# A change to a kernel

A Trainium2 kernel in raw Bass. Each change is traced through the code before it is run; then its result is given, and at the end why.

## The inputs

From the reference program:

~~~python
D_MODEL = 1024
BATCH = 1
SEQ = 256
DEPTH = 2
ATTN_HEADS = 16
HEAD_DIM = 64
ATTN_WIDTH = ATTN_HEADS * HEAD_DIM
IDX_HEADS = 8
IDX_DIM = 64
IDX_SCALE = (IDX_HEADS ** -0.5) * (IDX_DIM ** -0.5)
TOPK_MAX = 256
Q_BLOCK = 128
ROPE_THETA = 10000.0
D_INNER = 2 * D_MODEL
SSM_HEAD_DIM = 64
SSM_HEADS = D_INNER // SSM_HEAD_DIM
SSM_GROUPS = 4
HEADS_PER_GROUP = SSM_HEADS // SSM_GROUPS
D_STATE = 128
SSM_CONV = 4
SSM_CHUNK = 256
XBC_WIDTH = D_INNER + 2 * SSM_GROUPS * D_STATE
D_FF = 2816
FFN_CONV = 3
EPS = 1e-6
SPLITS = (ATTN_WIDTH, ATTN_WIDTH, ATTN_WIDTH, IDX_HEADS * IDX_DIM, IDX_DIM, IDX_HEADS,
          D_INNER, XBC_WIDTH, SSM_HEADS, D_MODEL, D_MODEL)
IN_WIDTH = sum(SPLITS)
SPLIT_POINTS = tuple(int(v) for v in np.cumsum(SPLITS)[:-1])
DEPTH_2 = 1
N_HEADS = D_MODEL // HEAD_DIM
N_MOBA = N_HEADS // 4
N_FOX = (N_HEADS - N_MOBA) // 2
N_DIL = N_HEADS - N_MOBA - N_FOX
N_ALIBI = N_MOBA + N_DIL
MOBA_BLOCK = 256
MOBA_TOPK = 3
MOBA_QCHUNK = 32
def setup_inputs(seed=0):
    out = dict(first_inputs(seed))
    for name, value in second_inputs(seed + 1).items():
        if name != "x":
            out[name + "_2"] = value
    return out
def setup_inputs(seed=0):
    import zlib
    import numpy as np
    out = dict(_drawn_inputs(seed))
    spreads = {}
    factors = {'q_norm_g': 7.449,
     'k_norm_g': 7.283,
     'ssm_conv_b': 8.0,
     'd_skip': 3.242,
     'ffn_conv_b': 8.0,
     'attn_norm_2': 2.978,
     'q_gain_2': 6.313,
     'k_gain_2': 6.254,
     'out_gain_2': 4.468,
     'mlp_norm_2': 3.542}
    for name, (base, spread) in spreads.items():
        noise = np.random.default_rng([zlib.crc32(name.encode()), seed]).standard_normal(out[name].shape)
        drawn = base * np.exp(spread * noise) if base else spread * noise
        out[name] = __import__('jax').numpy.asarray(drawn.astype(out[name].dtype))
    for name, factor in factors.items():
        out[name] = (out[name] * factor).astype(out[name].dtype)
    return out
~~~

## The kernel

This version passes the check below. Parts that the changes do not touch are left out, as marked.

~~~python
import math
from contextlib import ExitStack
import numpy as np
import concourse.bass as bass
from concourse import mybir
ds = bass.ds
P = 128
SEQ, D, DEPTH = 256, 1024, 2
TT = SEQ // P
KT = D // P
HEADS, HD = 16, 64
IDX_HEADS = 8
# ... lines 13 to 16 left out
SSM_HEADS, SSM_GROUPS, D_STATE = D_INNER // HD, 4, 128
XBC_TILES = (D_INNER + 2 * SSM_GROUPS * D_STATE) // P
# ... lines 19 to 23 left out
SCALE = HD ** -0.5
NEG = -1e30
PICKED = -3e38
CW = 3 * P
# ... lines 28 to 81 left out
CONST_PARTS = [("ident", P), ("causal", CW), ("inv", HD // 2)]
CST = {}
# ... lines 84 to 86 left out
    _at += _w
CST_W = _at
PRM2_W = 3 * KT + 1
class Banks:
    def __init__(self, new_bank, new_sem, name, per_layer):
        self.bank = [new_bank(f"{name}_bank{b}") for b in range(2)]
        self.full = [new_sem(f"{name}_full{b}") for b in range(2)]
        self.read = [new_sem(f"{name}_read{b}") for b in range(2)]
        self.per_layer = per_layer
    def use(self, l, i):
        b = i % 2
        return b, l * ((self.per_layer + 1 - b) // 2) + i // 2
def build(nc, x_t, c_col, pos, consts, alibi, params, b_ada, params2, rows2, w_ada0, w_ada, stream, out):
    f32, f32r, bf16, i32 = mybir.dt.float32, mybir.dt.float32r, mybir.dt.bfloat16, mybir.dt.int32
    ALU, ACT, AX = mybir.AluOpType, mybir.ActivationFunctionType, mybir.AxisListType
    ctx = ExitStack()
    with ctx:
        def sb(name, shape, dt=f32):
            return ctx.enter_context(nc.sbuf_tensor(name, shape, dt))
        def sem(name):
            return ctx.enter_context(nc.semaphore(name))
        w_raw = sb("w_raw", [P, RING, CHUNK])
        w_hi = sb("w_hi", [P, RING, CHUNK], f32r)
        w_lo = sb("w_lo", [P, RING, CHUNK], f32r)
        XT = sb("residual", [P, KT, SEQ])
        ada_w = sb("ada_w", [P, 2, KT * P])
        CB = sb("c_dot_b", [P, SSM_GROUPS, CW])
        ada_acc = sb("ada_acc", [P, 2, D])
        cst = sb("consts_sb", [P, CST_W])
        prm = sb("params_sb", [P, PRM_W])
        prm2 = sb("params2_sb", [P, PRM2_W])
# ... lines 118 to 125 stand in the diff
        pos_f = sb("pos_f", [P, TT])
        sc_tab = sb("sin_cos", [P, 2, TT, 32])
        rt = sb("rope_tables", [P, 4, TT, 32])
        rs = sb("rstd_row", [P, 2, SEQ])
        probs = sb("probs", [P, 2, CW])
        probsT = sb("probsT", [P, 2, CW])
        keep_bias = sb("keep_bias", [P, CW])
        work = sb("work", [P, 4, 512])
        small = sb("small", [P, 256])
        root = sb("head_root", [P, 3, 32])
        neg_max = sb("neg_max", [P, HEADS, TT])
        q_scale = sb("q_scale", [P, HEADS, TT])
        row_sum = sb("row_sum", [P, HEADS, TT])
        table = sb("table", [P, 1])
        row_inv = sb("row_inv", [P, HEADS, TT])
        iw = sb("idx_w", [P, TT, IDX_HEADS])
        dt_s = sb("dt", [P, TT, 32])
        neg_cs = sb("neg_cs", [P, TT, 32])
        a_row = work[0:32, 2, 0:SEQ]
        cs_row = sb("cs_row", [P, SEQ])
        cs_split = sb("cs_split", [P, SEQ], f32r)
        pick = sb("pick", [P, 32], f32r)
        conv = sb("conv", [P, 2, 512])
        rope_work = conv[:].rearrange("p a (b n) -> p (a b) n", b=2)
        q_squares = work[:, 2:4, 0:SEQ]
        def overlay(*sets):
            out, widest, top = [], 0, None
            for parts in sets:
                with ExitStack() as st:
                    row = []
                    total = 0
                    for name, shape, dt in parts:
                        row.append(st.enter_context(nc.sbuf_tensor(name, shape, dt)))
                        total += int(np.prod(shape[1:])) * 4
                    out.append(row)
                    if total > widest:
                        widest = total
            ctx.enter_context(nc.sbuf_tensor("region_" + sets[0][0][0], [P, widest // 4], f32))
# ... lines 164 to 166 left out
        region = overlay(
            [("qkv", [P, 3, TT, D], f32),
             ("iq", [P, TT, 512], f32), ("iqT", [P, 4, SEQ], f32), ("ik", [P, TT, P], f32), ("ikT", [P, SEQ], f32),
             ("idx_relu", [P, 2, CW], f32), ("idx_score", [P, CW], f32), ("idx_left", [P, CW], f32),
# ... lines 171 to 176 left out
            [("pad_c", [P, 40 * SEQ], f32), ("alibi_sb", [P, 10, CW], f32), ("g_fox", [P, 3, SEQ], f32)],
# ... lines 178 to 184 left out
        ident = cst[:, slice(*CST["ident"])]
# ... lines 186 to 190 left out
        def bank(name):
            return ctx.enter_context(nc.psum_tensor(name, [P, 512], f32))
        gemm = [bank("gemm_bank0"), bank("gemm_bank1")]
        gemm_read = [sem("gemm_read0"), sem("gemm_read1")]
        S = Banks(bank, sem, "score", 60)
        T = Banks(bank, sem, "turn", 45)
        O = Banks(bank, sem, "outp", 22)
        mod_ps = S.bank[1][:, CW:CW + 2 * KT]
# ... lines 199 to 217 left out
        set_up, c_ready, sin_arg, sin_done = sem("set_up"), sem("c_ready"), sem("sin_arg"), sem("sin_done")
# ... lines 219 to 223 left out
        decay_done, qk_reduced = sem("decay_done"), sem("qk_reduced")
# ... lines 225 to 279 left out
        def _(sp):
# ... lines 281 to 295 left out
            sp.dma_start(keep_bias[:, 0:P], consts[:, CST_W:CST_W + P]).then_inc(in_full, 16)
# ... lines 297 to 350 left out
        def _(act):
# ... lines 352 to 378 left out
            def h_high(l, which, bias):
                n = 2 * l + which
                for kt in range(KT):
                    act.wait_ge(h_scaled, n * KT + kt + 1)
                    if bias is None:
                        A(HH[:, kt, :], sq[:, kt, :], ACT.Copy).then_inc(h_hi_ready, 1)
                    else:
                        A(HH[:, kt, :], sq[:, kt, :], ACT.Identity, bias=bias[:, kt:kt + 1]).then_inc(h_hi_ready, 1)
            def norm(l, which, bias):
                sum_root(l, which)
                h_high(l, which, bias)
# ... lines 390 to 411 left out
            def head_exp(l, h):
                b = h % 2
                act.wait_ge(max_ready, l * HEADS + h + 1)
                A(probs[:, b, 0:P], probs[:, b, 0:P], ACT.Exp, scale=-1.0, bias=neg_max[:, h, 0:1], accum_out=row_sum[:, h, 0:1])
                A(probs[:, b, P:CW], probs[:, b, P:CW], ACT.Exp, scale=-1.0, bias=neg_max[:, h, 1:2],
# ... lines 417 to 450 left out
                b, k = O.use(DEPTH, O2_AT + r)
                act.wait_ge(o_full, 6 * DEPTH + 2 + r)
                A(work[:, r, :], O.bank[b][:], ACT.Square).then_inc(o_squared, 1)
                A(o_raw[:, 2 * r:2 * r + 2, :], O.bank[b][:].rearrange("p (k t) -> p k t", k=2), ACT.Copy).then_inc(O.read[b], 1)
            def value_evac(u):
                j = u - V_V
                bank_u, read = unit_done(DEPTH, u)
                A(qkv[:, 2, :, 256 * j:256 * j + 256], bank_u[:].rearrange("p (t n) -> p t n", t=TT), ACT.Copy).then_inc(read, 1)
            def gate_evac(u):
                bank_u, read = unit_done(DEPTH, u)
                if u == V_GA:
                    A(g_fox[:, 0:2, :], bank_u[:].rearrange("p (k t) -> p k t", k=2), ACT.Tanh, scale=0.5).then_inc(read, 1)
                else:
                    A(g_fox[:, 2, :], bank_u[:, 0:SEQ], ACT.Tanh, scale=0.5).then_inc(read, 1)
            def heads_root(l, i):
                act.wait_ge(qk_sum, DEPTH + i + 1)
                A(root[:, i, :], small[:, 64 + 32 * i:96 + 32 * i], ACT.Abs_reciprocal_sqrt).then_inc(qk_root, 1)
            def span_first(n, at, spans):
                act.wait_ge(span_mean, n + 1)
                a, e = spans
                A(span_root[:, a:e, :], S.bank[at][:, 0:(e - a) * SEQ].rearrange("p (k t) -> p k t", k=e - a),
                  ACT.Abs_reciprocal_sqrt).then_inc(span_guess, 1)
            def o2_high(kt):
                act.wait_ge(o_scaled, kt + 1)
                A(OTH[:, kt, :], o_raw[:, kt, :], ACT.Copy, scale=0.5 if 2 <= kt < 5 else 1.0).then_inc(oT_hi_ready, 1)
            def y_high(l, f0, f1):
                if f0 == 4:
                    act.wait_ge(chunk_done, unit_end(l, U_SO - 1))
                for f in range(f0, f1):
                    act.wait_ge(y_scaled, l * 16 + f + 1)
                    A(y_halves(f)[0], zg[:, f, :], ACT.Copy).then_inc(y_hi, 1)
# ... lines 482 to 489 stand in the diff
                A(dst[:, 2 * r:2 * r + 2, :], T.bank[b][:], ACT.Copy).then_inc(T.read[b], 1)
            def turn_evac(l, h, t0):
                b, k = T.use(l, t0 + h)
                act.wait_ge(T.full[b], k + 1)
                A(probsT[:, h % 2, :], T.bank[b][:, 0:CW], ACT.Copy).then_inc(T.read[b], 1)
            def square_y(l, f):
                act.wait_ge(y_gated, l * 16 + f + 1)
                if f % 4 == 0 and f:
                    b, k = T.use(l, T_SUM[f // 4 - 1])
                    act.wait_ge(T.full[b], k + 1)
                A(work[:, f % 4, SEQ:2 * SEQ], zg[:, f, :], ACT.Square).then_inc(y_sq, 1)
            def o_high(l, t0, r):
                b, k = T.use(l, t0 + r)
                act.wait_ge(T.full[b], k + 1)
                A(OTH[:, 2 * r:2 * r + 2, :], T.bank[b][:], ACT.Copy).then_inc(oT_hi_ready, 1)
            act.wait_ge(c_full, 16)
            A(small[:, 0:KT], c_act[:], ACT.Tanh, scale=0.5).then_inc(c_ready, 1)
            act.wait_ge(x_full, 16)
            for j in range(4):
                square(j)
            act.wait_ge(sin_arg, 1)
            A(sc_tab[:], sc_tab[:], ACT.Sin).then_inc(sin_done, 1)
            sum_root(0, 0)
            for g in range(RING):
                high(g)
            act.wait_ge(shift_ready, 1)
            h_high(0, 0, mod[:, 0, 0:KT])
            for l in range(DEPTH):
                if l:
                    norm(l, 0, mod[:, l, 0:KT])
                ahead(l, ORDER[0:6])
                act.wait_ge(sp_in, l + 1)
                A(small[:, 0:64], small[:, 0:64], ACT.Exp).then_inc(sp_exp, 1)
                A(small[:, 128:160], prm[:, slice(*PRM["alog"])], ACT.Exp).then_inc(sp_exp, 1)
# ... lines 524 to 529 left out
                for i in range(12):
# ... lines 531 to 535 left out
                    for j in range(2):
                        t = 2 * v + j
                        A(conv[:, i % 2, j * SEQ:(j + 1) * SEQ], bank_u[:, j * SEQ:(j + 1) * SEQ], ACT.Identity,
                          scale=col("convw", 3 * XBC_TILES + t), bias=col("convb", t)).then_inc(conv_first, 1)
                    if i:
                        conv_silu(i - 1)
                    if 2 <= i < 6:
                        for h in range(2 * i - 4, 2 * i - 2):
                            b, k = S.use(l, S_IDX + h)
                            act.wait_ge(S.full[b], k + 1)
                            if h >= 2:
                                act.wait_ge(relu_used, l * IDX_HEADS + h - 1)
                            A(idx_relu[:, h % 2, :], S.bank[b][:, 0:CW], ACT.Relu).then_inc(S.read[b], 1)
# ... lines 549 to 558 left out
                def late_unit(u):
# ... lines 560 to 563 left out
                    else:
                        j = 2 * ((u - U_GA) % 4)
                        A(gates[:, (u - U_GA) // 4, j:j + 2, :], bank_u[:].rearrange("p (k t) -> p k t", k=2), ACT.Tanh,
                          scale=0.5).then_inc(read, 1)
# ... lines 568 to 613 left out
                def mix_high(j):
                    act.wait_ge(mix_ready, l * 4 + j + 1)
                    A(HH[:, 2 * j:2 * j + 2, :], gates[:, 0, 2 * j:2 * j + 2, :], ACT.Copy, scale=0.5).then_inc(mix_hi, 1)
# ... lines 617 to 634 left out
                for u in range(U_UP, U_DN):
# ... lines 636 to 641 left out
                    for j in range(2):
                        t = j * FT + i
                        a = A(conv[:, i % 2, j * SEQ:(j + 1) * SEQ], bank_u[:, j * SEQ:(j + 1) * SEQ], ACT.Identity,
                              scale=col("ffnw", 2 * 2 * FT + t), bias=col("ffnb", t))
# ... lines 646 to 656 left out
            for u in range(0, V_V):
                ahead(l, crossed(u)[0:3] if u == 0 else crossed(u - 1)[3:] if u == 1 else parts(u, u + 1))
                if u == V_GB:
                    heads_root(l, 0)
                    act.wait_ge(sp_in, l + 1)
                    A(softplus_in[:], softplus_in[:], ACT.Exp).then_inc(sp_exp, 1)
# ... lines 663 to 674 left out
            A(table[:], ones[:, 0:1], ACT.Exp)
# ... lines 676 to 694 left out
            for u in range(V_UP, V_DN):
# ... lines 696 to 701 left out
                A(conv[:, i % 2, :], gemm[u % 2][:], ACT.Relu).then_inc(up_first, 1)
# ... lines 703 to 707 left out
        def _(dve):
            V = nc.vector
            def stt(out, in0, scalar, in1, op0, op1):
                return V.scalar_tensor_tensor(out=out, in0=in0, scalar=scalar, in1=in1, op0=op0, op1=op1)
            def mods(a, n, ps):
                V.tensor_tensor(mod_flat[:, a:a + n], ps, bada[:, a:a + n], ALU.add)
            def ada(i):
# ... lines 715 to 720 left out
                else:
                    dve.drain()
                    stt(acc, ada_w[:, i % 2, :], c_act[:, k:k + 1], acc, ALU.mult, ALU.add).then_inc(ada_used, 1)
            def rsqrt(r, v, w):
                stt(w, r, -0.5, r, ALU.mult, ALU.mult)
# ... lines 726 to 728 left out
                ins = stt(r, w, 1.5, r, ALU.add, ALU.mult)
# ... lines 730 to 735 left out
            def newton(l, i):
                b, k = O.use(l, i)
                m, r = O.bank[b][:, 0:SEQ], rs[:, 0, :]
                stt(m, m, -0.5, r, ALU.mult, ALU.mult)
# ... lines 740 to 742 left out
                stt(m, m, 1.5, r, ALU.add, ALU.mult)
                dve.drain()
            def by_root(l, i, kt):
                b, k = O.use(l, i)
                ins = stt(sq[:, kt, :], XT[:, kt, :], gain[:, kt:kt + 1], O.bank[b][:, 0:SEQ], ALU.mult, ALU.mult)
# ... lines 748 to 750 left out
            def norm(l, which, g_col, scale_col, shift):
# ... lines 752 to 754 left out
                else:
                    stt(gain[:], scale_col, 1.0, g_col, ALU.add, ALU.mult)
# ... lines 757 to 762 left out
                def low(kt):
# ... lines 764 to 766 left out
                    else:
                        stt(HL[:, kt, :], sq[:, kt, :], shift[:, kt:kt + 1], HH[:, kt, :].bitcast(f32),
# ... lines 769 to 810 left out
            def softplus_series(z, z2, s):
                V.tensor_scalar(s, z2, 1.0 / 17, None, ALU.mult)
                for d in (15, 13, 11, 9, 7, 5, 3):
                    dve.drain()
                    stt(s, s, 1.0 / d, z2, ALU.add, ALU.mult)
                dve.drain()
                stt(s, s, 1.0, z, ALU.add, ALU.mult)
            def softplus_join(x, s):
                V.tensor_scalar(x, x, 0.0, None, ALU.max)
                dve.drain()
                stt(x, s, 2.0, x, ALU.mult, ALU.add)
# ... lines 822 to 830 left out
            def attention(l, bias_of, between):
                s0, t0, o0 = (S_AT, T_AT, O_AT) if l < DEPTH else (S2_AT, T2_AT, O2_AT)
                def turn_evac(h):
                    b, k = T.use(l, t0 + h)
                    dve.wait_ge(T.full[b], k + 1)
                    V.tensor_copy(probsT[:, h % 2, :], T.bank[b][:, 0:CW]).then_inc(T.read[b], 1)
                def normalise(q4):
# ... lines 838 to 842 left out
                    for tt in range(TT):
                        o = O.bank[b][:].rearrange("p (h t d) -> p h t d", h=4, t=TT)[:, :, tt, :]
                        ins = V.tensor_tensor(o_mix[:, tt, 64 * h0:64 * h0 + 256].rearrange("p (h d) -> p h d", d=HD), o,
                                              row_inv[:, h0:h0 + 4, tt].unsqueeze(2).to_broadcast([P, 4, HD]), ALU.mult)
                    ins.then_inc(O.read[b], 1)
                    dve.drain().then_inc(o_ready, 1)
                def divided(h):
# ... lines 850 to 852 left out
                    for a, e, tt in ((0, P, 0), (P, CW, 1)):
                        p = probs[:, h % 2, a:e]
                        ins = V.tensor_scalar(p, p, row_inv[:, h, tt:tt + 1], None, ALU.mult)
                    ins.then_inc(probs_ready, 1)
                def head_max(h):
                    b, k = S.use(l, s0 + h)
                    dve.wait_ge(S.full[b], k + 1)
# ... lines 860 to 862 left out
                    if l < DEPTH and h in (2, 12):
                        mods(ada_column(6 * l + 1 + h // 12), KT, S.bank[b][:, CW:CW + KT])
                    bias = bias_of(h)
                    for a, e, tt in ((0, P, 0), (P, CW, 1)):
                        scale = q_scale[:, h, tt:tt + 1] if l < DEPTH else -SCALE
                        ins = V.tensor_tensor_reduce(out=probs[:, h % 2, a:e], in0=S.bank[b][:, a:e], in1=bias[:, a:e], scale=scale,
                                                     scalar=-PICKED, op0=ALU.add, op1=ALU.min, accum_out=neg_max[:, h, tt:tt + 1])
                    ins.then_inc(S.read[b], 1)
# ... lines 871 to 884 left out
                    normalise(3)
                    for r in range(3):
                        o_low(l, T_OT, r)
                    between(HEADS // 2)
                    o_low(l, T_OT, 3)
            def o_low(l, t0, r):
                b, k = T.use(l, t0 + r)
                dve.wait_ge(oT_hi_ready, l * 4 + r + 1)
                V.tensor_tensor(OTL[:, 2 * r:2 * r + 2, :], T.bank[b][:].rearrange("p (k t) -> p k t", k=2),
                                OTH[:, 2 * r:2 * r + 2, :].bitcast(f32), ALU.subtract).then_inc(T.read[b], 1)
            def mix_down(l, j):
                dve.wait_ge(mix_hi, l * 4 + j + 1)
                stt(HL[:, 2 * j:2 * j + 2, :], gates[:, 0, 2 * j:2 * j + 2, :], 0.5,
                    HH[:, 2 * j:2 * j + 2, :].bitcast(f32), ALU.mult, ALU.subtract).then_inc(mix_low, 1)
            def squares_added(n, j):
                dve.wait_ge(sq_ready, 4 * n + j)
                a, b = sq[:, 0:2, :], sq[:, 2 * j - 2:2 * j, :]
                ins = V.tensor_tensor(a, a, b, ALU.add)
                if j == 3:
                    ins.then_inc(sq_summed, 1)
                else:
                    dve.drain()
            def add_to_x(l, o, j, g_col):
                b, k = gemm_use(l, o)
                for i in range(2):
                    g = 1.0 if g_col is None else g_col[:, 2 * j + i:2 * j + i + 1]
                    ins = stt(XT[:, 2 * j + i, :], gemm[b][:, i * SEQ:(i + 1) * SEQ], g, XT[:, 2 * j + i, :], ALU.mult, ALU.add)
                ins.then_inc(gemm_read[b], 1)
            V.memset(ones[:], 1.0)
            V.memset(cs_row[:], 0.0)
            dve.wait_ge(c_ready, 1)
            stt(small[:, 0:KT], small[:, 0:KT], 1.0, c_act[:], ALU.add, ALU.mult)
# ... lines 917 to 927 stand in the diff
            ang, turns = work[:, 0, 0:64], work[:, 1, 0:64]
            for tt in range(TT):
                V.tensor_scalar(ang[:, 32 * tt:32 * tt + 32], inv_freq, pos_f[:, tt:tt + 1], None, ALU.mult)
            magic = 1.5 * 2.0 ** 23
            for i, shift in ((0, 0.0), (1, 0.25)):
                r = sc_tab[:, i].rearrange("p t e -> p (t e)")
                dve.drain()
                V.tensor_scalar(turns, ang, 1.0 / (2 * math.pi), shift, ALU.mult, ALU.add)
                dve.drain()
                V.tensor_scalar(turns, turns, magic, None, ALU.add)
                dve.drain()
                V.tensor_scalar(turns, turns, magic, None, ALU.subtract)
                dve.drain()
                stt(r, turns, -two_pi[0], ang, ALU.mult, ALU.add)
                for part in two_pi[1:]:
                    dve.drain()
                    stt(r, turns, -part, r, ALU.mult, ALU.add)
                dve.drain()
                V.tensor_scalar(r, r, i * math.pi / 2, 3.1415925, ALU.add, ALU.min)
                dve.drain()
                V.tensor_scalar(r, r, -3.1415925, None, ALU.max)
            dve.drain().then_inc(sin_arg, 1)
            def first_rows(v, tiles):
                acc = ada_acc[:, v, :]
                for k in tiles:
                    dve.wait_ge(first_full[KT * v + k], 16)
                    dve.drain()
                    if k == (SHIFT_COLUMNS if v else 0):
                        ins = V.tensor_scalar(acc, ada_first[:, KT * v + k, :], c_act[:, k:k + 1], None, ALU.mult)
                    else:
                        ins = stt(acc, ada_first[:, KT * v + k, :], c_act[:, k:k + 1], acc, ALU.mult, ALU.add)
                    ins.then_inc(first_used, 1)
            def first_norm():
# ... lines 961 to 971 left out
                stt(gain[:], mod[:, 0, 8:16], 1.0, col("norm1", 0, KT), ALU.add, ALU.mult)
# ... lines 973 to 975 left out
                def low(kt):
                    dve.wait_ge(h_hi_ready, kt + 1)
                    stt(HL[:, kt, :], sq[:, kt, :], mod[:, 0, kt:kt + 1], HH[:, kt, :].bitcast(f32), ALU.add, ALU.subtract
# ... lines 979 to 988 left out
            for l in range(DEPTH):
# ... lines 990 to 1011 left out
                stt(small[:, 0:64], d2, -1.0, d2, ALU.mult, ALU.min).then_inc(sp_in, 1)
# ... lines 1013 to 1016 left out
                def conv_taps(i):
# ... lines 1018 to 1020 left out
                    for d in range(1, SSM_CONV):
                        if d > 1:
                            dve.drain()
                        for j in range(2):
                            o = j * SEQ
                            c = conv[:, i % 2, o + d:o + SEQ]
                            ins = stt(c, gemm[b][:, o:o + SEQ - d], col("convw", (3 - d) * XBC_TILES + 2 * v + j), c, ALU.mult, ALU.add)
# ... lines 1028 to 1034 left out
                def idx_scores(heads):
                    for h in heads:
                        b, k = S.use(l, S_IDX + h)
                        dve.wait_ge(S.read[b], k + 1)
                        for a, e, tt in ((0, P, 0), (P, CW, 1)):
                            if h == 0:
                                ins = V.tensor_scalar(idx_score[:, a:e], idx_relu[:, 0, a:e], iw[:, tt, 0:1], None, ALU.mult)
                            else:
                                ins = stt(idx_score[:, a:e], idx_relu[:, h % 2, a:e], iw[:, tt, h:h + 1], idx_score[:, a:e],
                                          ALU.mult, ALU.add)
                        ins.then_inc(relu_used, 1)
                        dve.drain()
                    if heads[-1] == IDX_HEADS - 1:
                        stt(idx_score[:], idx_score[:], IDX_SCALE, causal, ALU.mult, ALU.add)
                def running_sum():
                    b, k = T.use(l, T_A)
                    dve.wait_ge(T.full[b], k + 1)
                    V.tensor_copy(a_row, T.bank[b][0:32, 0:SEQ]).then_inc(T.read[b], 1)
                    dve.drain()
                    V.tensor_tensor_scan(out=cs_row[0:32, :], data0=ones[0:32, 0:1].to_broadcast([32, SEQ]), data1=a_row, initial=0.0,
                                         op0=ALU.mult, op1=ALU.add)
                    dve.drain()
                    V.tensor_copy(cs_split[0:32, :], cs_row[0:32, :])
                    dve.drain()
                    V.tensor_tensor(cs_split[32:64, :], cs_row[0:32, :], cs_split[0:32, :].bitcast(f32), ALU.subtract
                                    ).then_inc(cs_ready, 1)
                def top_eight(i):
                    src = idx_left if i else idx_score
                    dve.drain()
                    for a, e, tt in ((0, P, 0), (P, CW, 1)):
                        V.max(small[:, 224 + 8 * tt:232 + 8 * tt], src[:, a:e])
                    dve.drain()
                    for a, e, tt in ((0, P, 0), (P, CW, 1)):
                        V.match_replace(out=idx_left[:, a:e], in_to_replace=small[:, 224 + 8 * tt:232 + 8 * tt], in_values=src[:, a:e],
                                        imm_value=PICKED)
# ... lines 1070 to 1076 stand in the diff
                    h0 = 16 * hf + 4 * r
                    for tt in range(TT):
                        ins = V.tensor_tensor(xdt[:, tt, 256 * r:256 * r + 256].rearrange("p (h d) -> p h d", d=HD),
                                              T.bank[b][:, 256 * tt:256 * tt + 256].rearrange("p (h d) -> p h d", d=HD),
                                              dt_s[:, tt, h0:h0 + 4].unsqueeze(2).to_broadcast([P, 4, HD]), ALU.mult)
                    ins.then_inc(T.read[b], 1)
                for i in range(12):
                    conv_taps(i)
                    if i < 2:
                        idx_turned((0, 1) if i == 0 else (2,))
                    if i == 1:
                        dve.wait_ge(sp_exp, 2 * l + 2)
                        softplus(d2, small[:, 0:64], small[:, 160:224], work[:, 3, 0:64], O.bank[1][:, 0:64])
                        V.scalar_tensor_tensor(out=small[:, 0:64].rearrange("p (t h) -> p t h", t=TT), in0=dt_s[:], scalar=-1.0,
                                               in1=bc3(small[:, 128:160], 32, TT), op0=ALU.mult, op1=ALU.mult).then_inc(a_ready, 1)
                    elif 3 <= i < 6:
                        idx_scores((2 * i - 6, 2 * i - 5))
                    elif i in (6, 7):
                        idx_scores((i,))
                    elif i >= 8:
                        if i > 8:
                            top_eight(i - 9)
                        group_product(i - 8)
                        if i == 8:
                            running_sum()
                for i in range(8):
                    if i < 5:
                        top_eight(3 + i)
                    if i == 4:
                        dve.drain()
                        V.tensor_scalar(keep_bias[:], idx_left[:], -2e38, NEG, ALU.is_gt, ALU.mult)
                        dve.drain()
                        V.tensor_tensor(keep_bias[:], keep_bias[:], causal, ALU.add)
# ... lines 1110 to 1115 stand in the diff
                    if 3 <= i < 7:
                        x_by_dt(0, i - 3)
                    if i == 7:
                        tables(PRM["qg"][0])
                    ada(ada_tile(l, "scan", i))
                def decayed(h):
                    return probs[:, h % 2, :] if h % 4 < 2 else probsT[:, h % 2, :]
                def decay(h):
                    b, k = S.use(l, S_SSM + h)
                    n = l * 32 + h
                    dve.wait_ge(decay_done, n + 1)
                    if n >= 4:
                        dve.wait_ge(y_done, n - n % 2 - 2)
                    V.tensor_tensor(decayed(h), S.bank[b][:, 0:CW], CB[:, h // 8, :], ALU.mult).then_inc(S.read[b], 1)
                    dve.drain().then_inc(g_ready, 1)
                def y_gate(f):
                    b, k = O.use(l, O_Y + f)
                    dve.wait_ge(y_done, l * 32 + 2 * f + 2)
                    if f == 2:
                        mods(ada_column(6 * l), KT, O.bank[b][:, SEQ:SEQ + KT])
                    y = O.bank[b][:, 0:SEQ]
                    stt(y, xs[:, f, :], col("skip", f), y, ALU.mult, ALU.add)
                    dve.drain()
                    V.tensor_tensor(zg[:, f, :], y, zg[:, f, :], ALU.mult).then_inc(y_gated, 1)
                    dve.drain().then_inc(O.read[b], 1)
                def token_unit(u):
                    i, j = (u - U_Q) // 4, (u - U_Q) % 4
                    bank_u, read = unit_done(l, u)
                    src = by_head(bank_u[:].rearrange("p (t n) -> p t n", t=TT))
                    dve.wait_ge(qk_squared, l * 8 + u - U_Q + 1)
                    ins, views = rope_products(src, 4, [rt[:, q] for q in range(4)], rope_work)
                    ins.then_inc(read, 1)
                    sums = small[:, 64 + 32 * i:96 + 32 * i].rearrange("p (t h) -> p t h", t=TT)[:, :, 4 * j:4 * j + 4]
                    V.tensor_reduce(out=sums, in_=by_head(q_squares), axis=AX.X, op=ALU.add).then_inc(qk_reduced, 1)
                    rope_sums(by_head(qkv[:, i, :, 256 * j:256 * j + 256]), views)
                    if u == U_Q + 3:
                        dve.drain().then_inc(q_rot, 1)
                        tables(PRM["kg"][0])
                def y_added(i):
                    dve.wait_ge(y_sq, l * 16 + 4 * i + 4)
                    a = work[:, 0:2, SEQ:2 * SEQ]
                    V.tensor_tensor(a, a, work[:, 2:4, SEQ:2 * SEQ], ALU.add).then_inc(y_summed, 1)
                def y_mean(hf):
                    for gi in range(2):
                        b, k = T.use(l, T_SUM[2 * hf + gi])
                        dve.wait_ge(T.full[b], k + 1)
                        V.tensor_scalar(work[:, gi, 0:SEQ], T.bank[b][:, 0:SEQ], 1.0 / 512, EPS, ALU.mult, ALU.add
                                        ).then_inc(T.read[b], 1)
                def y_scale(f):
                    stt(zg[:, f, :], zg[:, f, :], col("ssmn", f), rs[:, f // 4 % 2, :], ALU.mult, ALU.mult).then_inc(y_scaled, 1)
# ... lines 1166 to 1232 left out
                def ssm_output(j):
                    bank_u, read = unit_done(l, U_SO + j)
                    g = flat(gates[:, 1, 2 * j:2 * j + 2, :])
                    stt(g, g, 1.0, bank_u[:], ALU.add, ALU.mult).then_inc(read, 1)
# ... lines 1237 to 1245 left out
                attention(l, lambda h: keep_bias, between)
                for i in range(14, 16):
                    ada(ada_tile(l, "attention", i))
                for j in range(4):
                    bank_u, read = unit_done(l, U_AO + j)
                    g = flat(gates[:, 0, 2 * j:2 * j + 2, :])
                    stt(g, g, 1.0, bank_u[:], ALU.add, ALU.mult).then_inc(read, 1)
# ... lines 1253 to 1272 left out
                for u in range(U_UP, U_DN):
# ... lines 1274 to 1276 left out
                    for d in range(1, FFN_CONV):
                        if d > 1:
                            dve.drain()
                        for j in range(2):
                            o = j * SEQ
                            c = conv[:, i % 2, o + d:o + SEQ]
                            ins = stt(c, gemm[b][:, o:o + SEQ - d], col("ffnw", (2 - d) * 2 * FT + j * FT + i), c, ALU.mult, ALU.add)
# ... lines 1284 to 1336 left out
            stt(softplus_in, softplus_x, -1.0, softplus_x, ALU.mult, ALU.min).then_inc(sp_in, 1)
# ... lines 1338 to 1351 left out
            V.tensor_scalar(cs_split[0:N_FOX, :], cs_row[0:N_FOX, :], 1.0 / SCALE, None, ALU.mult)
            dve.drain()
            stt(cs_split[32:32 + N_FOX, :], cs_row[0:N_FOX, :], 1.0 / SCALE, cs_split[0:N_FOX, :].bitcast(f32), ALU.mult, ALU.subtract
# ... lines 1355 to 1367 left out
            def span_mean_of(n, at, widths):
                b, k = S.use(l, S2_SUM + n)
                dve.wait_ge(S.full[b], k + 1)
                for i, w in enumerate(widths):
                    m = S.bank[b][:, i * SEQ:(i + 1) * SEQ]
                    ins = V.tensor_scalar(m, m, 1.0 / w, EPS, ALU.mult, ALU.add)
                ins.then_inc(span_mean, 1)
            def span_newton(n, a, e):
                m = S.bank[S.use(l, S2_SUM + n)[0]][:, 0:(e - a) * SEQ]
                r = span_root[:, a:e, :].rearrange("p k t -> p (k t)")
                dve.wait_ge(span_guess, n + 1)
                stt(m, m, -0.5, r, ALU.mult, ALU.mult)
# ... lines 1380 to 1382 left out
                stt(r, m, 1.5, r, ALU.add, ALU.mult)
                dve.drain()
            def o2_scaled(kt):
                span = 0 if kt < 2 else 1 if kt < 5 else 2
                ins = stt(o_raw[:, kt, :], o_raw[:, kt, :], prm2[:, 2 * KT + kt:2 * KT + kt + 1], span_root[:, span, :], ALU.mult, ALU.mult)
                if span == 1:
                    dve.drain()
                    ins = stt(o_raw[:, kt, :], g_fox[:, kt - 2, :], 1.0, o_raw[:, kt, :], ALU.add, ALU.mult)
                ins.then_inc(o_scaled, 1)
            def o2_low(kt):
                dve.wait_ge(oT_hi_ready, 4 * DEPTH + kt + 1)
                if 2 <= kt < 5:
                    stt(OTL[:, kt, :], o_raw[:, kt, :], 0.5, OTH[:, kt, :].bitcast(f32), ALU.mult, ALU.subtract).then_inc(oT_ready, 1)
# ... lines 1396 to 1428 left out
            for u in range(V_UP, V_DN):
# ... lines 1430 to 1434 left out
                stt(ff[i % 4][:], gemm[b][:], 0.0, conv[:, i % 2, :], ALU.max, ALU.mult).then_inc(gemm_read[b], 1)
# ... lines 1436 to 1442 left out
        def _(pe):
            M = nc.tensor.matmul
            def products(passes, first, last):
                for i, (o, a, b) in enumerate(passes):
                    ins = M(o, a, b, start=first and i == 0, stop=last and i == len(passes) - 1, skip_group_check=True)
                return ins
# ... lines 1449 to 1474 left out
            def feature_chunk(g, out, xh, xl, k0, first, last):
# ... lines 1476 to 1486 left out
                products(passes, first, last).then_inc(chunk_done, 1)
            def token_chunk(g, out, xh, xl, k0, first, last):
# ... lines 1489 to 1499 left out
                products(passes, first, last).then_inc(chunk_done, 1)
            def narrow_chunk(g, out, xh, xl, k0, first, last):
# ... lines 1502 to 1509 left out
                products(passes, first, last).then_inc(chunk_done, 1)
# ... lines 1511 to 1574 left out
            def from_norm(l, which, u, tile_of, chunk):
# ... lines 1576 to 1580 left out
                for kt in range(KT // 2):
                    pe.wait_ge(h_ready, n + kt + 1)
                    for v in (u, u + 1):
                        ins = products(tile_of(chunk_at(l, v, 0), gemm_of(l, v), HH, HL, kt, kt), kt == 0, False)
# ... lines 1585 to 1589 left out
            def turn(l, i, blocks):
                b, out = take(T, l, i)
                for c, rows, src, n in blocks:
                    ins = nc.tensor.transpose(out[0:rows, c:c + n], src, ident[0:n, 0:n])
                ins.then_inc(T.full[b], 1)
            def turn_token(l, i, x, r):
                turn(l, i, [(j * SEQ + tt * P, P, x[:, tt, 256 * r + j * P:256 * r + j * P + P], P)
                            for j in range(2) for tt in range(TT)])
            def turn_tokens(l, t0, src_of, rounds):
                for r in range(rounds):
                    src = src_of(r)
                    turn(l, t0 + r, [(j * SEQ + tt * P, P, src[:, tt, j * P:(j + 1) * P], P)
                                     for j in range(2) for tt in range(TT)])
            def attention(l):
                s0, t0, o0 = (S_AT, T_AT, O_AT) if l < DEPTH else (S2_AT, T2_AT, O2_AT)
                def scores(p):
                    (b0, even), (b1, odd) = take(S, l, s0 + 2 * p), take(S, l, s0 + 2 * p + 1)
                    if l < DEPTH and p in (1, 6):
                        ada_sum(6 * l + 1 + p // 6, even[:, CW:CW + KT])
# ... lines 1609 to 1613 left out
                    for o, row in forgets:
                        products([(o[:, 0:P], row, cs_split[:, 0:P])], False, True)
                    ins = [M(even[:, P:CW], qT[lo, p, P:SEQ], kT[lo, p, :], start=True, stop=True),
                           M(odd[:, P:CW], qT[hi, p, P:SEQ], kT[hi, p, :], start=True, stop=True)]
                    for i, (o, row) in enumerate(forgets):
                        ins[i] = products([(o[:, P:CW], row, cs_split[:, :])], False, True)
                    ins[0].then_inc(S.full[b0], 1)
                    ins[1].then_inc(S.full[b1], 1)
                def values(h):
# ... lines 1623 to 1632 left out
                    ins = M(O.bank[b][:, c + HD:c + P], pT[:, 2 * P:CW], v[:, 1, :], start=False, stop=True)
                    if h % 4 == 3:
                        ins.then_inc(o_full, 1)
                def pair_values(p):
# ... lines 1637 to 1648 left out
                    for r, h in rows:
                        ins = M(o[r, c + P:c + SEQ], qkv[:, 2, 1, h * HD:(h + 1) * HD], probsT[:, h % 2, SEQ:CW], start=False, stop=True)
# ... lines 1651 to 1659 left out
                def o_sums(n, groups):
                    b, out = take(S, l, S2_SUM + n)
# ... lines 1662 to 1665 left out
                    ins.then_inc(S.full[b], 1)
# ... lines 1667 to 1708 left out
            pe.wait_ge(set_up, 1)
# ... lines 1710 to 1715 left out
            for l in range(DEPTH):
                from_norm(l, 0, U_IDX, token_tile, token_chunk)
                unit(l, U_IDX + 2, token_chunk, HH, HL)
                def index_pair(p):
                    (b0, even), (b1, odd) = take(S, l, S_IDX + 2 * p), take(S, l, S_IDX + 2 * p + 1)
# ... lines 1721 to 1723 left out
                    M(even[:, P:CW], iqT[lo, p, P:SEQ], ikT[lo, :], start=True, stop=True).then_inc(S.full[b0], 1)
                    M(odd[:, P:CW], iqT[hi, p, P:SEQ], ikT[hi, :], start=True, stop=True).then_inc(S.full[b1], 1)
                def group_product(g):
                    pe.wait_ge(conv_act, l * 12 + 4)
                    b, o = take(S, l, S_CB + g)
                    M(o[:, 0:SEQ], bc[:, g, 0:P], bc[:, SSM_GROUPS + g, :], start=True, stop=True)
                    M(o[:, SEQ:CW], bc[:, g, P:SEQ], bc[:, SSM_GROUPS + g, P:SEQ], start=True, stop=True).then_inc(S.full[b], 1)
                def x_turn(hf, r):
                    pe.wait_ge(conv_act, l * 12 + 8 + 4 * hf)
                    turn(l, T_X[hf] + r, [(tt * SEQ + j * P, P, xs[:, 8 * hf + 2 * r + j, tt * P:(tt + 1) * P], P)
                                          for tt in range(TT) for j in range(2)])
                for i in range(12):
                    unit(l, U_XBC + i, feature_chunk, HH, HL)
                    if i == 0:
                        pe.wait_ge(idx_rot, l + 1)
                        turn_tokens(l, T_IQ, lambda r: iq[:, :, 256 * r:256 * r + 256], 2)
                    elif i == 1:
                        turn(l, T_IQ + 2, [(tt * P, P, ik[:, tt, :], P) for tt in range(TT)])
                    elif i < 6:
                        if i == 2:
                            for r in range(3):
                                arrived(T, l, T_IQ + r)
                        index_pair(i - 2)
                    elif i == 6:
                        pe.wait_ge(a_ready, l + 1)
                        turn(l, T_A, [(tt * P, 32, small[:, 32 * tt:32 * tt + 32], P) for tt in range(TT)])
                    else:
                        if i < 11:
                            group_product(i - 7)
                        else:
                            pe.wait_ge(cs_ready, l + 1)
                            b, o = take(T, l, T_CS)
                            for tt in range(TT):
                                ins = nc.tensor.transpose(o[:, 32 * tt:32 * tt + 32], cs_row[0:32, tt * P:(tt + 1) * P], ident[0:32, 0:32])
                            ins.then_inc(T.full[b], 1)
                for i in range(8):
                    unit(l, U_Z + i, feature_chunk, HH, HL)
                    if 2 <= i < 6:
                        x_turn(0, i - 2)
# ... lines 1763 to 1770 stand in the diff
                def pair_y(h):
                    pe.wait_ge(g_ready, l * 32 + h + 2)
                    b, out = take(O, l, O_Y + h // 2)
                    if h == 4:
                        ada_sum(6 * l, out[:, SEQ:SEQ + KT])
                    lo, hi = slice(0, HD), slice(HD, P)
                    c = (h % 16) * HD
                    for r, i in ((lo, 0), (hi, 1)):
                        M(out[r, 0:SEQ], xdt[:, 0, c + i * HD:c + i * HD + HD], decayed(h + i)[:, 0:SEQ], start=True, stop=False)
                    for r, i in ((lo, 0), (hi, 1)):
                        ins = M(out[r, P:SEQ], xdt[:, 1, c + i * HD:c + i * HD + HD], decayed(h + i)[:, SEQ:CW],
                                start=False, stop=True)
                    ins.then_inc(y_done, 2)
                def y_sum(i):
                    b, out = take(T, l, T_SUM[i])
                    pe.wait_ge(y_summed, 4 * l + i + 1)
                    for f in range(2):
                        ins = M(out[:, 0:SEQ], ones[:, 0:P], work[:, f, SEQ:2 * SEQ], start=f == 0, stop=f == 1)
                    ins.then_inc(T.full[b], 1)
                def late_part(u, p):
                    part(l, u, p, token_chunk if u < U_GA else feature_chunk, HH, HL)
                decay_exponents(0)
                for h in range(16):
                    part(l, *scan_part(h), token_chunk, HH, HL)
                    decay_exponents(h + 1)
                    if h % 2:
                        pair_y(h - 1)
                    if h == 0:
                        for r in range(4):
                            arrived(T, l, T_X[0] + r)
                    if h == 11:
# ... lines 1802 to 1894 left out
def shape_constants():
# ... lines 1896 to 1904 left out
    seen = (dist <= 128) * 1.0 + (dist % 4 == 0) + (dist % 16 == 0)
# ... lines 1906 to 1908 left out
    for h in range(N_DIL):
        alibi.append(blocks(np.where((s <= t) & (seen > 0), (np.log(np.maximum(seen, 1.0)) - slopes[h] * dist) / SCALE, NEG)))
    return consts.astype(np.float32), np.stack(alibi, axis=1).astype(np.float32)
# ... lines 1912 to 1959 left out
def kernel(x, c, positions, w_ada, b_ada, norm1_g, w_in, q_norm_g, k_norm_g, ssm_conv_w, ssm_conv_b, dt_bias, a_log,
# ... lines 1961 to 1993 left out
    args, ins = [], {}
    for name, a in arrays.items():
        ins[f"in_{name}"] = np.ascontiguousarray(a)
        args.append(nc.dram_tensor(f"in_{name}", a.shape, mybir.dt.from_np(a.dtype), kind="ExternalInput").ap())
# ... lines 1998 to 2001 left out
~~~

## The check

Each version is built for the chip and then run in the instruction-level simulator with its race detector on. The run must end, and the outputs must be finite and agree with the reference within bounds. A version can fail by a data race, a semaphore race, a deadlock, NaN or inf, wrong values, a read of memory that it has not written, or a refusal by the build. The simulator fills memory that was never written with NaN and refuses most reads of bytes that still belong to an earlier tile.

## Change 1, to the kernel above

~~~diff
--- before.py
+++ after.py
@@ -118,8 +118,8 @@
         bada = sb("b_ada_sb", [P, DEPTH * 48])
         mod = sb("mod", [P, DEPTH, 48])
         gain = sb("gain", [P, KT])
-        ident_b = sb("ident_b", [P, P], bf16)
-        maskT_b = sb("maskT_b", [P, P], bf16)
+        seen_T = sb("seen_T", [P, P], bf16)
+        pos_cs = sb("pos_cs", [P, TT, 32])
         ones = sb("ones", [P, P])
         c_act = sb("c_act", [P, KT])
         pos_i = sb("pos_i", [P, TT], i32)
@@ -482,8 +482,13 @@
             def decayed_exp(l, h):
                 b, k = S.use(l, S_SSM + h)
                 act.wait_ge(S.full[b], k + 1)
-                A(S.bank[b][:, 0:2 * P], S.bank[b][:, 0:2 * P], ACT.Exp, bias=neg_cs[:, 0, h:h + 1])
-                A(S.bank[b][:, 2 * P:CW], S.bank[b][:, 2 * P:CW], ACT.Exp, bias=neg_cs[:, 1, h:h + 1]).then_inc(decay_done, 1)
+                o = S.bank[b]
+                for c, tt in ((0, 0), (SEQ, 1)):
+                    A(o[:, c:c + P], o[:, c:c + P], ACT.Relu, scale=-1.0, bias=pos_cs[:, tt, h:h + 1])
+                A(o[:, P:SEQ], o[:, P:SEQ], ACT.Exp, bias=neg_cs[:, 0, h:h + 1])
+                act.drain()
+                seen = o[:].rearrange("p (b c) -> p b c", b=2)[:, :, 0:P]
+                A(seen, seen, ACT.Exp, scale=-1.0).then_inc(decay_done, 1)
             def turn_round(l, i, dst, r):
                 b, k = T.use(l, i)
                 act.wait_ge(T.full[b], k + 1)
@@ -917,11 +922,10 @@
             dve.drain()
             V.tensor_scalar(c_act[:], small[:, 0:KT], 0.5, None, ALU.mult).then_inc(c_silu, 1)
             dve.wait_ge(in_full, 48)
-            V.tensor_copy(ident_b[:], ident)
             V.tensor_tensor(pick[:], ident[:, 0:32], ident[:, 32:64], ALU.add)
             V.tensor_scalar(cs_split[64:P, 0:P], ident[64:P, :], 0.0, None, ALU.mult)
             V.tensor_scalar(cs_split[64:P, P:SEQ], ident[64:P, :], 0.0, None, ALU.mult)
-            V.tensor_copy(maskT_b[:], keep_bias[:, 0:P]).then_inc(set_up, 1)
+            V.tensor_scalar(seen_T[:], keep_bias[:, 0:P], -1.0, None, ALU.is_ge).then_inc(set_up, 1)
             V.tensor_copy(pos_f[:], pos_i[:])
             dve.drain()
             two_pi = (6.28125, float(np.float32(2 * math.pi - 6.28125)), float(2 * math.pi - 6.28125 - float(np.float32(2 * math.pi - 6.28125))))
@@ -1070,7 +1074,9 @@
                 def group_product(g):
                     b, k = S.use(l, S_CB + g)
                     dve.wait_ge(S.full[b], k + 1)
-                    V.tensor_copy(CB[:, g, :], S.bank[b][:, 0:CW]).then_inc(S.read[b], 1)
+                    V.tensor_tensor(CB[:, g, 0:P], S.bank[b][:, 0:P], seen_T[:], ALU.mult)
+                    V.tensor_copy(CB[:, g, P:SEQ], S.bank[b][:, P:SEQ])
+                    V.tensor_tensor(CB[:, g, SEQ:CW], S.bank[b][:, SEQ:CW], seen_T[:], ALU.mult).then_inc(S.read[b], 1)
                 def x_by_dt(hf, r):
                     b, k = T.use(l, T_X[hf] + r)
                     dve.wait_ge(T.full[b], k + 1)
@@ -1110,6 +1116,7 @@
                     if i == 1:
                         b, k = T.use(l, T_CS)
                         dve.wait_ge(T.full[b], k + 1)
+                        V.tensor_copy(pos_cs[:], T.bank[b][:, 0:64].rearrange("p (t h) -> p t h", t=TT))
                         V.tensor_scalar(neg_cs[:], T.bank[b][:, 0:64].rearrange("p (t h) -> p t h", t=TT), -1.0, None, ALU.mult
                                         ).then_inc(T.read[b], 1)
                         dve.drain().then_inc(ncs_ready, 1)
@@ -1763,8 +1770,7 @@
                 def decay_exponents(h):
                     b, o = take(S, l, S_SSM + h)
                     row = pick[:, h:h + 1].to_broadcast([P, P])
-                    ins = products([(o[:, 0:SEQ], row, cs_split[:, :]), (o[:, SEQ:CW], row, cs_split[:, P:SEQ]),
-                                    (o[:, 0:P], ident_b[:], maskT_b[:]), (o[:, SEQ:CW], ident_b[:], maskT_b[:])], True, True)
+                    ins = products([(o[:, 0:SEQ], row, cs_split[:, :]), (o[:, SEQ:CW], row, cs_split[:, P:SEQ])], True, True)
                     ins.then_inc(S.full[b], 1)
                 def decayed(h):
                     return probs[:, h % 2, :] if h % 4 < 2 else probsT[:, h % 2, :]
~~~

### Trace

1. The hunks, in order.
 - Allocations: `ident_b` and `maskT_b` (bf16 [P, P]) go; `seen_T` (bf16 [P, P]) and `pos_cs` (fp32 [P, 2, 32]) come.
 - ACT `decayed_exp`: two Exps on `S.bank[b]` become two Relus, an Exp, a drain and one strided Exp; `decay_done` is incremented on the last.
 - DVE set-up: the copy to `ident_b` goes; `seen_T` is made from `keep_bias[:, 0:P]` and carries `set_up`.
 - DVE `group_product`: one copy of [P, 384] becomes multiply, copy, multiply; `S.read[b]` is on the last.
 - DVE, `i == 1`: an extra copy of the T_CS bank to `pos_cs`.
 - PE `decay_exponents`: four passes become two; `S.full[b]` is on the last.

2. Space. Removed per partition: 128·2 + 128·2 = 512 bytes. Added: 128·2 + 2·32·4 = 512 bytes. The total is unchanged.

3. The removed names. Apart from their allocations, `ident_b` and `maskT_b` occur in the printed code only in the set-up and in the two dropped passes. Left-out lines cannot be inspected for other uses; no printed line needs them.

4. Set-up. Who writes `keep_bias[:, 0:P]` before the new read? The DMA `sp.dma_start(keep_bias[:, 0:P], consts[:, CST_W:CST_W + P])` increments `in_full`, and `dve.wait_ge(in_full, 48)` stands before the read, as it did before the old copy. The later overwrite of `keep_bias` is by DVE itself, at `i == 4` of the z loop, with drains between. The removed instruction took no wait with it. `set_up` still gets one increment, from the last DVE instruction after `pick` and `cs_split`, so `pe.wait_ge(set_up, 1)` is met as before.

5. What does `is_ge -1.0` yield? The old mask was added to an exponent, so a seen element had to be 0 and an unseen one strongly negative. Hence 1.0 for seen and 0.0 for unseen, both exact in bf16. The building of the constant is left out, but those values follow from its old use.

6. PE passes, h = 0. `products(..., True, True)` gives `start=True` to `o[:, 0:SEQ]` only; the second pass, `o[:, SEQ:CW]`, has `start=False`. Does the second add onto stale data? The Trainium skill's PSUM page says a first matmul of a group clears the written bits over its whole 2 KiB bank in the quadrants it writes, and that a later matmul without the flag overwrites where the bit is clear. Output is 128 partitions, so all four quadrants are cleared; columns 256..383 are overwritten. Each column in 0..383 is written exactly once, and `S.full[b]` rises once, from the second pass, as it formerly did from the fourth. `pick` has ones at rows h and 32+h, and `cs_split` rows 64..127 are zero, so o[s, t] = cs_t for the head. The case is identical for h = 15 and h = 31.

7. ACT values. For c = 0, tt = 0 and c = 256, tt = 1 the Relu forms max(cs_s − cs_t, 0). `a` is `-dt * exp(alog)`, so cs falls with t. For t ≥ s the argument is non-negative up to rounding and the final Exp with scale −1 gives exp(cs_t − cs_s), the old value. For t < s the Relu gives 0 and Exp gives 1, finite. The middle block, columns 128..255, is s block 0 against t block 1: all seen, and plain Exp with `neg_cs[:, 0]` matches the old first call. Nothing can overflow.

8. Where does the mask now enter? `decay(h)` computes `S.bank[b][:, 0:CW] * CB[:, h // 8, :]`. `CB` columns 0..127 and 256..383 are multiplied by `seen_T`, so 1 · 0 = 0 for unseen entries. Orientation: the old pass was `ident_b`ᵀ @ `maskT_b` into those same two column blocks, with s on partitions, and `group_product` on PE uses the same s-by-t blocks. Both agree.

9. Does the strided view hit the right columns? `o[:].rearrange("p (b c) -> p b c", b=2)` splits 512 columns into 2 × 256; `[:, :, 0:P]` picks 0..127 and 256..383. These are exactly the Relu outputs. The middle block and `mod_ps` at columns 384 and up are untouched. Partition comes from dim 0 and the later step of 256 stays inside one bank row.

10. ACT ordering. The last Exp reads what two Relus wrote on the same engine. `act.drain()` stands between, and the PSUM page says a drain waits for the engine to go fully idle. The middle Exp also precedes that drain, so `decay_done` on the last Exp covers it too. Increments remain one per head, and `dve.wait_ge(decay_done, n + 1)` counts n = 0, 1, ..., 63 unchanged.

11. `pos_cs` before its first read. DVE writes it after `dve.wait_ge(T.full[b], k + 1)`, then writes `neg_cs`, then `dve.drain().then_inc(ncs_ready, 1)`. Whatever ACT waits for before reading `neg_cs` covers `pos_cs` as well; that ACT wait is in lines left out. Could the T bank be released early? `T.read[b]` sits on the later `neg_cs` instruction of the same strict-FIFO engine, behind the copy, and both read the same 64 columns. Could layer 1 overwrite `pos_cs` while layer 0's Relu reads it? Its write comes one instruction before `neg_cs`, behind the layer-1 T_CS turn. That turn needs `cs_ready` of layer 1, made by DVE after its layer-0 `decay(31)` had waited for `decay_done` 32; DVE order therefore puts the write behind every layer-0 reader.

12. `group_product` operands. In each multiply one input is PSUM fp32 and the other SBUF bf16, output SBUF fp32; the limit of one PSUM tensor input on VectorE holds. Shapes are all [P, 128]. The three write disjoint columns, so there is no hazard among them, and `S.read[b]` on the third follows the earlier reads in queue order. `seen_T` was written during set-up, with many drains in between. `CB[:, 3, :]`, last written at i = 11, is read in `decay` only after the z loop, whose `top_eight` calls drain.

13. Bank sharing. During the ACT chain PE cannot retake bank b until `S.read[b]`, which DVE gives after `decay_done`; DVE's access waits for that same semaphore. No two engines meet in the bank. No wait was added anywhere, and the increments keep their counts and their places between the waits, so no cycle can have formed.

14. Weighing. No fault was met on the printed lines. The riskiest new access is the strided Exp over freshly written Relu results in PSUM, closed by `act.drain()`; next is the `pos_cs` read, covered by the drain carrying `ncs_ready`. Left-out uses of the removed names and the unseen ACT wait are the remaining doubt. The version should pass.

Verdict before the run: it passes the check (chance of passing: 90 in 100).

### Result

The version passed the check. It also gave the right result on a Trainium2 chip.

## Why change 1 passed

A near version produced NaN or inf:

~~~text
NonfiniteError: dt.float32@score_bank0_set:[[512, 128], [1, 256]]_acted has 349 nonfinite elements, 1.0650634765625%
~~~

From that version to this one:

~~~diff
--- before.py
+++ after.py
@@ -119,5 +119,6 @@
         mod = sb("mod", [P, DEPTH, 48])
         gain = sb("gain", [P, KT])
-        seen_T = sb("seen_T", [P, P])
+        seen_T = sb("seen_T", [P, P], bf16)
+        pos_cs = sb("pos_cs", [P, TT, 32])
         ones = sb("ones", [P, P])
         c_act = sb("c_act", [P, KT])
@@ -482,6 +483,11 @@
                 b, k = S.use(l, S_SSM + h)
                 act.wait_ge(S.full[b], k + 1)
-                A(S.bank[b][:, 0:2 * P], S.bank[b][:, 0:2 * P], ACT.Exp, bias=neg_cs[:, 0, h:h + 1])
-                A(S.bank[b][:, 2 * P:CW], S.bank[b][:, 2 * P:CW], ACT.Exp, bias=neg_cs[:, 1, h:h + 1]).then_inc(decay_done, 1)
+                o = S.bank[b]
+                for c, tt in ((0, 0), (SEQ, 1)):
+                    A(o[:, c:c + P], o[:, c:c + P], ACT.Relu, scale=-1.0, bias=pos_cs[:, tt, h:h + 1])
+                A(o[:, P:SEQ], o[:, P:SEQ], ACT.Exp, bias=neg_cs[:, 0, h:h + 1])
+                act.drain()
+                seen = o[:].rearrange("p (b c) -> p b c", b=2)[:, :, 0:P]
+                A(seen, seen, ACT.Exp, scale=-1.0).then_inc(decay_done, 1)
             def turn_round(l, i, dst, r):
                 b, k = T.use(l, i)
@@ -1111,4 +1117,5 @@
                         b, k = T.use(l, T_CS)
                         dve.wait_ge(T.full[b], k + 1)
+                        V.tensor_copy(pos_cs[:], T.bank[b][:, 0:64].rearrange("p (t h) -> p t h", t=TT))
                         V.tensor_scalar(neg_cs[:], T.bank[b][:, 0:64].rearrange("p (t h) -> p t h", t=TT), -1.0, None, ALU.mult
                                         ).then_inc(T.read[b], 1)
@@ -1127,5 +1134,5 @@
                     if n >= 4:
                         dve.wait_ge(y_done, n - n % 2 - 2)
-                    stt(decayed(h), S.bank[b][:, 0:CW], 1.0, CB[:, h // 8, :], ALU.min, ALU.mult).then_inc(S.read[b], 1)
+                    V.tensor_tensor(decayed(h), S.bank[b][:, 0:CW], CB[:, h // 8, :], ALU.mult).then_inc(S.read[b], 1)
                     dve.drain().then_inc(g_ready, 1)
                 def y_gate(f):
~~~

With the two mask passes gone from `decay_exponents`, an unseen entry (t < s) holds a plain `cs_t`. Exponentiating it with `neg_cs` gives exp(`cs_t` − `cs_s`), and `cs` falls with t, so that exponent is positive and its Exp can exceed what fp32 holds. The zeros of `seen_T` come only later, through `CB`.

The near version did this with `A(S.bank[b][:, 0:2 * P], S.bank[b][:, 0:2 * P], ACT.Exp, bias=neg_cs[:, 0, h:h + 1])`. The message names `score_bank0`, 128 partitions by 256 columns, which is that instruction's output: 349 of 32768, or 1.065 %. They are likely unseen entries of columns 0 to 127, since columns 128 to 255 are all seen and have exponents of at most 0. Its `ALU.min` with 1.0 on DVE comes after the write that the checker refuses. The refusal of a nonfinite engine output is taken from the message.

This version clamps first: `ACT.Relu, scale=-1.0, bias=pos_cs[:, tt, h:h + 1]` makes an unseen exponent 0, and `A(seen, seen, ACT.Exp, scale=-1.0)` then gives 1, which the zero in `CB` removes. Seen entries keep their old value. The original kernel was protected by adding `maskT_b` before its Exp.

This version was right on a chip; no chip run of the near one is shown.

The trace in hindsight. The forecast was right. Step 7 decided it: "For t < s the Relu gives 0 and Exp gives 1, finite", with step 8 showing that the zero factor in `CB` then removes that 1. Step 5 inferred the mask's contents from its former use, the constant's construction being left out; step 3 could not see every use of the removed names; step 11 left ACT's wait for `neg_cs` unseen. The passing run settles these for the checked inputs. Step 14 ranked the `act.drain()` ordering as the riskiest access; the only failing run shown concerns the clamp, and no run shown tests the code without the drain.

To carry over. When an additive mask before an Exp becomes a multiplicative mask after it, check that every masked exponent is clamped before the Exp itself, because this checker refuses a nonfinite intermediate even where a later min would bound it.
